# A change to a kernel

A Trainium2 kernel in Tile. Each change is traced through the code before it is run; then its result is given, and at the end why.

## The inputs

From the reference program:

~~~python
D_MODEL = 1024
BATCH = 1
SEQ = 2048
DEPTH = 1
CHUNK = 64
N_LEFT_CHUNKS = 8
BAND = (N_LEFT_CHUNKS + 1) * CHUNK
ATT_HEADS = 8
ATT_HEAD_DIM = 64
D_ATT = ATT_HEADS * ATT_HEAD_DIM
D_CONV = D_MODEL // 2
CONV_WIDTH = 3
MAX_REL = 128
N_REL = 2 * MAX_REL + 1
EPS = 1e-6
NEG_BIG = -1e30
IN_SIZES = (D_ATT, D_ATT, D_ATT, D_ATT, D_CONV, D_CONV, D_CONV, D_CONV, D_MODEL, D_MODEL)
IN_COLS = sum(IN_SIZES)
IN_SPLITS = tuple(int(s) for s in np.cumsum(IN_SIZES)[:-1])
kernel_name = "hybrid_chunk_attn_shortconv_gated_block"
_drawn_inputs = setup_inputs
def setup_inputs(seed: int = 0) -> dict:
    key = jax.random.key(seed)
    ks = jax.random.split(key, 12)
    f32 = jnp.float32
    x = jax.random.normal(ks[0], (BATCH, SEQ, D_MODEL), f32)
    norm_g = 1.0 + 0.05 * jax.random.normal(ks[1], (DEPTH, D_MODEL), f32)
    w_in = jax.random.normal(ks[2], (DEPTH, D_MODEL, IN_COLS), f32) * D_MODEL ** -0.5
    rel_bias = 0.2 * jax.random.normal(ks[3], (DEPTH, ATT_HEADS, N_REL), f32)
    w_att_out = jax.random.normal(ks[4], (DEPTH, D_ATT, D_MODEL), f32) * D_ATT ** -0.5
    conv_w = jax.random.normal(ks[5], (DEPTH, CONV_WIDTH, D_CONV), f32) * CONV_WIDTH ** -0.5
    conv_b = 0.02 * jax.random.normal(ks[6], (DEPTH, D_CONV), f32)
    w_conv_out = jax.random.normal(ks[7], (DEPTH, D_CONV, D_MODEL), f32) * D_CONV ** -0.5
    w_out = jax.random.normal(ks[8], (DEPTH, D_MODEL, D_MODEL), f32) * D_MODEL ** -0.5
    final_norm_g = 1.0 + 0.05 * jax.random.normal(ks[9], (D_MODEL,), f32)
    return {"x": x, "norm_g": norm_g, "w_in": w_in, "rel_bias": rel_bias,
            "w_att_out": w_att_out, "conv_w": conv_w, "conv_b": conv_b,
            "w_conv_out": w_conv_out, "w_out": w_out, "final_norm_g": final_norm_g}
def setup_inputs(seed=0):
    import zlib
    import numpy as np
    out = dict(_drawn_inputs(seed))
    spreads = {}
    factors = {'rel_bias': 8.0, 'conv_b': 8.0}
    for name, (base, spread) in spreads.items():
        noise = np.random.default_rng([zlib.crc32(name.encode()), seed]).standard_normal(out[name].shape)
        drawn = base * np.exp(spread * noise) if base else spread * noise
        out[name] = __import__('jax').numpy.asarray(drawn.astype(out[name].dtype))
    for name, factor in factors.items():
        out[name] = (out[name] * factor).astype(out[name].dtype)
    return out
~~~

## The kernel

This version passes the check below.

~~~python
from contextlib import ExitStack
import concourse.bass as bass
import concourse.tile as tile
from concourse import mybir
from concourse.masks import make_identity
from concourse._compat import with_exitstack
F32 = mybir.dt.float32
F32R = mybir.dt.float32r
I32 = mybir.dt.int32
AF = mybir.ActivationFunctionType
ALU = mybir.AluOpType
PSUM = bass.MemoryType.PSUM
DRAM = bass.MemoryType.DRAM
P = 128
D_MODEL = 1024
SEQ = 2048
KT = D_MODEL // P
T = 1024
NH = SEQ // T
CH = 512
NCH = T // CH
HEADS = 8
DH = 64
HALO = 512
G = T // P
WIN = 640
MASKED = -8e30
LAG = 2
EPS = 1e-6
@with_exitstack
def block_kernel(ctx, tc, xT, wt, wy, wo, bias, ng, fg, cw, cb, outT):
    nc = tc.nc
    pool = lambda name, bufs=1, **k: ctx.enter_context(tc.tile_pool(name=name, bufs=bufs, **k))
    const = pool("const")
    hp = pool("hp", 2 * KT)
    rawp = pool("rawp", 2)
    wp = pool("wp", 2)
    tp = pool("tp", 4)
    small = pool("small", 3)
    dram = pool("dram", 1, space=DRAM)
    ps_d = pool("ps_d", 3, space=PSUM)
    ps_s = pool("ps_s", 1, space=PSUM)
    ps_t = pool("ps_t", 1, space=PSUM)
    ps_m = pool("ps_m", 1, space=PSUM)
    ident = const.tile([P, P], F32, name="ident")
    make_identity(nc, ident)
    ones = const.tile([P, 2], F32, name="ones")
    nc.vector.memset(ones, 1.0)
    ng_sb = const.tile([P, KT], F32, name="ng_sb")
    nc.sync.dma_start(ng_sb, ng)
    fg_sb = const.tile([P, KT], F32, name="fg_sb")
    nc.sync.dma_start(fg_sb, fg)
    cw_sb = const.tile([P, 4, 3], F32, name="cw_sb")
    nc.sync.dma_start(cw_sb, cw)
    cb_sb = const.tile([P, 4], F32, name="cb_sb")
    nc.sync.dma_start(cb_sb, cb)
    edge = const.tile([P, 4, 2], F32, name="edge")
    nc.vector.memset(edge, 0.0)
    k_halo = [dram.tile([P, HALO], F32, name=f"k_halo{h}") for h in range(HEADS)]
    v_d = [dram.tile([P, G, HEADS, P], F32, name=f"v{i}") for i in range(NH)]
    gate_d = [[dram.tile([P, T], F32, name=f"gate{i}_{d}") for d in range(KT)] for i in range(2)]
    mid_d = [dram.tile([P, T], F32, name=f"mid{c}") for c in range(8)]
    def rms_rows(sacc, lo, hi, rb):
        n = (hi - lo) // P
        ss = ps_m.tile([P, CH], F32, tag="m", name="ss")
        for j in range(n):
            nc.tensor.matmul(ss[:, 2 * j:2 * j + 2], lhsT=sacc[:, lo + j * P:lo + (j + 1) * P], rhs=ones, start=True, stop=True)
        v = small.tile([P, n], F32, name="rv", tag="rv")
        nc.vector.tensor_scalar(v, ss[:, 0:2 * n:2], 1.0 / D_MODEL, EPS, op0=ALU.mult, op1=ALU.add)
        y = small.tile([P, n], F32, name="ry", tag="ry")
        nc.vector.tensor_single_scalar(y.bitcast(I32), v.bitcast(I32), 1, op=ALU.logical_shift_right)
        nc.vector.tensor_scalar(y.bitcast(I32), y.bitcast(I32), -1, 0x5F3759DF, op0=ALU.mult, op1=ALU.add)
        a = small.tile([P, n], F32, name="ra", tag="ra")
        for _ in range(4):
            nc.vector.tensor_mul(a, y, y)
            nc.vector.scalar_tensor_tensor(a, a, -0.5, v, op0=ALU.mult, op1=ALU.mult)
            nc.vector.scalar_tensor_tensor(y, a, 1.5, y, op0=ALU.add, op1=ALU.mult)
        out = ps_m.tile([P, CH], F32, tag="m", name="rb")
        for j in range(n):
            nc.tensor.transpose(out=out[:, j * P:(j + 1) * P], in_=y[:, j:j + 1].to_broadcast([P, P]), identity=ident)
        nc.scalar.copy(rb[:, lo:hi], out[:, :hi - lo])
        return y
    def load_x(half):
        hi = [hp.tile([P, T], F32R, tag="h", name=f"hhi{half}_{k}") for k in range(KT)]
        lo = [hp.tile([P, T], F32R, tag="h", name=f"hlo{half}_{k}") for k in range(KT)]
        sacc = tp.tile([P, T], F32, tag="t", name="sacc")
        rb = tp.tile([P, T], F32, tag="rb", name="rb", bufs=1)
        ry = tp.tile([P, G], F32, tag="ry", name="ryh", bufs=2)
        hT = (hi, lo, rb, ry)
        for c in range(NCH):
            cs = slice(c * CH, (c + 1) * CH)
            for k in range(KT):
                xr = tp.tile([P, CH], F32, tag="x", name="xr", bufs=3)
                nc.sync.dma_start(xr, xT[half, k, :, cs])
                nc.scalar.activation(hi[k][:, cs], xr, AF.Identity, scale=ng_sb[:, k:k + 1])
                nc.vector.scalar_tensor_tensor(lo[k][:, cs], xr, ng_sb[:, k:k + 1], hi[k][:, cs].bitcast(F32), op0=ALU.mult, op1=ALU.subtract)
                if k == 0:
                    nc.scalar.activation(sacc[:, cs], xr, AF.Square)
                else:
                    nc.scalar.activation(xr, xr, AF.Square)
                    nc.vector.tensor_add(sacc[:, cs], sacc[:, cs], xr)
                yield hT
            y = rms_rows(sacc, c * CH, (c + 1) * CH, rb)
            nc.vector.tensor_copy(ry[:, c * CH // P:(c + 1) * CH // P], y)
            yield hT
    def split_w(src, own=False):
        raw = rawp.tile([P, KT, P], F32, tag="raw", name="wraw")
        nc.sync.dma_start(raw, src)
        if own:
            hi = hp.tile([P, KT, P], F32R, tag="h", name="wohi")
            lo = hp.tile([P, KT, P], F32R, tag="h", name="wolo")
        else:
            hi = wp.tile([P, KT, P], F32R, tag="whi", name="whi")
            lo = wp.tile([P, KT, P], F32R, tag="wlo", name="wlo")
        nc.scalar.copy(hi, raw)
        nc.vector.tensor_sub(lo, raw, hi.bitcast(F32))
        return hi, lo
    def dense(w, rhs, cs, k0=0, nk=KT):
        whi, wlo = w
        rhi, rlo = rhs
        bank = ps_d.tile([P, CH], F32, tag="d", name="ps_d")
        ps = bank[:, :cs.stop - cs.start]
        for k in range(nk):
            nc.tensor.matmul(ps, lhsT=whi[:, k0 + k, :], rhs=rhi[k][:, cs], start=(k == 0), stop=False)
            nc.tensor.matmul(ps, lhsT=whi[:, k0 + k, :], rhs=rlo[k][:, cs], start=False, stop=False)
            nc.tensor.matmul(ps, lhsT=wlo[:, k0 + k, :], rhs=rhi[k][:, cs], start=False, stop=(k == nk - 1))
        return ps
    def phase_m(half, hT, ab):
        heads = {}
        pairs = {}
        conv = {}
        hi_lo, rb, ry = hT[:2], hT[2], hT[3]
        pt = [[ab.tile([P, KT, 2 * P], F32R, name=f"pt{i}{s}", bufs=1, tag=f"pt{i}{s}") for s in "hl"] for i in range(2)]
        def scaled(ps, c):
            t = tp.tile([P, CH], F32, tag="x", name="sc", bufs=3)
            nc.vector.tensor_mul(t, ps, rb[:, c * CH:(c + 1) * CH])
            return t
        def values():
            for pr in range(4):
                raw = rawp.tile([P, KT, P], F32, tag="raw", name="wraw")
                nc.sync.dma_start(raw, wt[8 + pr])
                wh, wl = (t[:, :, (pr % 2) * P:(pr % 2 + 1) * P] for t in pt[pr // 2])
                nc.scalar.copy(wh, raw)
                nc.vector.tensor_sub(wl, raw, wh.bitcast(F32))
            for b in range(G):
                ts = slice(b * P, (b + 1) * P)
                ps = ps_d.tile([P, CH], F32, tag="d", name="ps_v")
                for i in range(2):
                    for k in range(KT):
                        h, l = hT[0][k][:, ts], hT[1][k][:, ts]
                        for n, (x, w) in enumerate(((h, pt[i][0]), (h, pt[i][1]), (l, pt[i][0]))):
                            nc.tensor.matmul(ps[:, 2 * P * i:2 * P * (i + 1)], lhsT=x, rhs=w[:, k, :], start=(k == 0 and n == 0), stop=(k == KT - 1 and n == 2))
                st = tp.tile([P, HEADS, P], F32R, tag="t", name="vst")
                src = ps.rearrange("p (h d) -> p h d", d=DH)
                nc.scalar.activation(st[:, :, 0:DH], src, AF.Identity, scale=ry[:, b:b + 1])
                nc.vector.scalar_tensor_tensor(st[:, :, DH:P], src, ry[:, b:b + 1], st[:, :, 0:DH].bitcast(F32), op0=ALU.mult, op1=ALU.subtract)
                nc.sync.dma_start(v_d[half][:, b, :, :], st.bitcast(F32))
            for i in range(2):
                for t in pt[i]:
                    nc.gpsimd.memset(t[:, 0:6, :].bitcast(F32), 0.0)
        def ev_qk(h):
            q1 = ab.tile([P, T], F32R, tag="q1", name="q1", bufs=2)
            q2 = ab.tile([P, T], F32R, tag="q2", name="q2", bufs=2)
            kk = ab.tile([P, HALO + T], F32R, tag="kk", name="kk", bufs=2)
            bs = ab.tile([P, WIN], F32, tag="bs", name="bs", bufs=2)
            vv = ab.tile([P, (HALO + T) // P, P], F32R, tag="vv", name="vv", bufs=2)
            heads[h] = (q1, q2, kk, bs, vv)
            nc.sync.dma_start(bs, bias[h])
            nc.vector.tensor_scalar_mul(bs, bs, 8.0)
            nc.vector.memset(bs[0:64, 576:640], MASKED)
            nc.vector.memset(bs[64:128, 0:64], MASKED)
            if half:
                nc.sync.dma_start(kk[:, :HALO].bitcast(F32), k_halo[h])
            def ev(ps, c):
                cs = slice(c * CH, (c + 1) * CH)
                ks = slice(HALO + c * CH, HALO + (c + 1) * CH)
                ps = scaled(ps, c)
                nc.scalar.copy(q1[0:64, cs], ps[0:64])
                nc.vector.tensor_sub(q1[64:128, cs], ps[0:64], q1[0:64, cs].bitcast(F32))
                nc.scalar.copy(q2[64:128, cs], ps[0:64])
                nc.vector.tensor_sub(q2[0:64, cs], ps[0:64], q1[0:64, cs].bitcast(F32))
                nc.scalar.copy(kk[64:128, ks], ps[64:128])
                nc.vector.tensor_sub(kk[0:64, ks], ps[64:128], kk[64:128, ks].bitcast(F32))
                if c == NCH - 1 and half < NH - 1:
                    nc.sync.dma_start(k_halo[h], kk[:, T:T + HALO].bitcast(F32))
            return ev
        def load_v(h):
            vv = heads[h][4]
            nb = HALO // P
            if half:
                nc.sync.dma_start(vv[:, :nb, :].bitcast(F32), v_d[half - 1][:, G - nb:, h, :])
            nc.sync.dma_start(vv[:, nb:, :].bitcast(F32), v_d[half][:, :, h, :])
        def ev_z(pr):
            zs = ab.tile([P, T], F32, tag="zs", name="zs", bufs=2)
            pairs[pr] = zs
            def ev(ps, c):
                cs = slice(c * CH, (c + 1) * CH)
                ps = scaled(ps, c)
                nc.scalar.activation(zs[:, cs], ps, AF.Tanh, scale=0.5)
                nc.vector.scalar_tensor_tensor(zs[:, cs], zs[:, cs], 1.0, ps, op0=ALU.add, op1=ALU.mult)
            return ev
        def ev_gate(i, d):
            def ev(ps, c):
                t = scaled(ps, c)
                nc.scalar.activation(t, t, AF.Tanh, scale=0.5)
                nc.sync.dma_start(gate_d[i][d][:, c * CH:(c + 1) * CH], t)
            return ev
        def ev_c(b):
            gcs = tp.tile([P, T], F32, tag="t", name="gcs")
            conv[b] = [gcs]
            def ev(ps, c):
                nc.vector.tensor_mul(gcs[:, c * CH:(c + 1) * CH], ps, rb[:, c * CH:(c + 1) * CH])
            return ev
        def ev_u(b):
            a = conv[b][0]
            v = tp.tile([P, T], F32, tag="t", name="cv")
            conv[b] += [v]
            def ev(ps, c):
                lo, hi = c * CH, (c + 1) * CH
                nc.vector.tensor_mul(a[:, lo:hi], ps, a[:, lo:hi])
                nc.vector.tensor_mul(a[:, lo:hi], a[:, lo:hi], rb[:, lo:hi])
                w = [cw_sb[:, b, i:i + 1] for i in range(3)]
                nc.vector.tensor_scalar(v[:, lo:hi], a[:, lo:hi], w[2], cb_sb[:, b:b + 1], op0=ALU.mult, op1=ALU.add)
                for s in (1, 2):
                    n = s if c == 0 else 0
                    nc.vector.scalar_tensor_tensor(v[:, lo + n:hi], a[:, lo + n - s:hi - s], w[2 - s], v[:, lo + n:hi], op0=ALU.mult, op1=ALU.add)
                    if n:
                        nc.vector.scalar_tensor_tensor(v[:, :n], edge[:, b, 2 - s:2 - s + n], w[2 - s], v[:, :n], op0=ALU.mult, op1=ALU.add)
                if c == NCH - 1:
                    nc.vector.tensor_copy(edge[:, b, :], a[:, T - 2:T])
            return ev
        def ev_b(b):
            def ev(ps, c):
                cs = slice(c * CH, (c + 1) * CH)
                v = conv[b][1]
                nc.vector.tensor_mul(v[:, cs], ps, v[:, cs])
                nc.vector.tensor_mul(v[:, cs], v[:, cs], rb[:, cs])
            return ev
        def ev_zc(b):
            def ev(ps, c):
                cs = slice(c * CH, (c + 1) * CH)
                v = conv[b][1]
                ps = scaled(ps, c)
                z = tp.tile([P, CH], F32, tag="x", name="zct", bufs=3)
                nc.scalar.activation(z, ps, AF.Tanh, scale=0.5)
                nc.vector.scalar_tensor_tensor(z, z, 1.0, ps, op0=ALU.add, op1=ALU.mult)
                nc.vector.tensor_mul(v[:, cs], v[:, cs], z)
                nc.sync.dma_start(mid_d[4 + b][:, cs], v[:, cs])
            return ev
        def att_s(h, g):
            q1, q2, kk, bs, _ = heads[h]
            nb = 5 if half else min(5, g + 1)
            n = nb * P
            k1 = HALO + (g + 1) * P
            ps = ps_s.tile([P, 2, CH], F32, tag="s", name="ps_s")
            parts = [(0, n)] if nb < 5 else [(0, WIN // 2), (1, WIN // 2)]
            for i, m in parts:
                for j, q in enumerate((q1, q2)):
                    nc.tensor.matmul(ps[:, i, :m], lhsT=q[:, g * P:(g + 1) * P], rhs=kk[:, k1 - n + i * m:k1 - n + (i + 1) * m], start=(j == 0), stop=(j == 1))
            if nb < 5:
                view, bv = ps[:, 0, :n], bs[:, WIN - n:]
            else:
                view, bv = ps[:, :, :WIN // 2], bs.rearrange("p (i m) -> p i m", i=2)
            nmax = small.tile([P, 1], F32, tag="nmax", name="nmax")
            nc.vector.tensor_tensor_reduce(out=view, in0=view, in1=bv, scale=-0.125, scalar=3.0e38, op0=ALU.add, op1=ALU.min, accum_out=nmax)
            pr = ab.tile([P, WIN], F32, tag="pr", name="pr", bufs=2)
            rs = small.tile([P, 1], F32, tag="rs", name="rs")
            out = pr[:, :n] if nb < 5 else pr.rearrange("p (i m) -> p i m", i=2)
            nc.scalar.activation(out, view, AF.Exp, bias=nmax, scale=-1.0, accum_out=rs)
            nc.vector.reciprocal(rs, rs)
            nc.vector.tensor_scalar_mul(pr[:, :n], pr[:, :n], rs)
            return pr, nb
        def att_t(h, g, pr, nb):
            hi, lo = pt[(g // 2) % 2]
            n = nb * P
            ps = ps_t.tile([P, 2 * CH], F32, tag="t", name="ps_t")
            for j in range(nb):
                nc.tensor.transpose(out=ps[:, j * P:(j + 1) * P], in_=pr[:, j * P:(j + 1) * P], identity=ident)
            o = g % 2
            js = slice(5 - nb + o, 5 + o)
            qs = slice(o * P, (o + 1) * P)
            src = ps[:, :n].rearrange("p (j q) -> p j q", q=P)
            nc.scalar.copy(hi[:, js, qs], src)
            nc.vector.tensor_sub(lo[:, js, qs], src, hi[:, js, qs].bitcast(F32))
        def att_v(h, g):
            hi, lo = pt[(g // 2) % 2]
            vs, zs = heads[h][4], pairs[h // 2]
            o = h % 2
            rows = slice(o * DH, (o + 1) * DH)
            cs = slice((g - 1) * P, (g + 1) * P)
            ps = ps_m.tile([P, 2 * P], F32, tag="m", name="po")
            base = HALO // P + g - 5
            js = [j for j in range(6) if half or base + j >= HALO // P]
            for i, j in enumerate(js):
                for s in (hi, lo):
                    nc.tensor.matmul(ps, lhsT=vs[:, base + j, :], rhs=s[:, j, :], start=(i == 0 and s is hi), stop=(i == len(js) - 1 and s is lo))
            tmp = small.tile([P, 2 * P], F32, tag="otmp", name="otmp", bufs=2)
            nc.scalar.copy(tmp[rows], ps[DH:P])
            nc.vector.tensor_add(tmp[rows], ps[0:DH], tmp[rows])
            nc.vector.tensor_mul(zs[rows, cs], tmp[rows], zs[rows, cs])
            if o == 1 and g == G - 1:
                nc.sync.dma_start(mid_d[h // 2], zs)
        qk, zz = 0, 12
        tB, tC, tU, tZ, gA, gC = 16, 20, 24, 28, 32, 40
        fill = []
        for b in range(4):
            fill += [(gA + 2 * b, lambda b=b: ev_gate(0, 2 * b)), (gC + 2 * b, lambda b=b: ev_gate(1, 2 * b)), (tC + b, lambda b=b: ev_c(b)), (tU + b, lambda b=b: ev_u(b)),
                     (gA + 2 * b + 1, lambda b=b: ev_gate(0, 2 * b + 1)), (gC + 2 * b + 1, lambda b=b: ev_gate(1, 2 * b + 1)), (tB + b, lambda b=b: ev_b(b)), (tZ + b, lambda b=b: ev_zc(b))]
        order = []
        def take(n):
            for _ in range(n):
                if fill:
                    order.append((*fill.pop(0), None))
        def head(h):
            order.append((qk + h, lambda: ev_qk(h), None))
            if h == 0:
                order.append((None, None, None))
            if h % 2 == 0:
                order.append((zz + h // 2, lambda: ev_z(h // 2), h))
            else:
                order[-1] = (*order[-1][:2], h)
        take(2)
        head(0)
        for h in range(HEADS):
            if h + 1 < HEADS:
                head(h + 1)
            take([5, 3, 5, 3, 5, 3, 3, 3][h])
        take(99)
        state = {}
        def stage(i):
            u = i - 2
            if u >= 0 and u % G % 2 == 1:
                att_v(u // G, u % G)
            if i - 1 >= 0 and i - 1 < HEADS * G:
                att_t((i - 1) // G, (i - 1) % G, *state.pop(i - 1))
            if i < HEADS * G:
                if i % G == 0:
                    load_v(i // G)
                state[i] = att_s(i // G, i % G)
        total = HEADS * G + 2
        done = 0
        ready = []
        start_at = None
        nchunks = sum(1 for o in order if o[0] is not None) * NCH
        tiles = [o[0] for o in order if o[0] is not None]
        w = split_w(wt[tiles[0]])
        n = 0
        i = 0
        for ti, mk, marks in order:
            if ti is None:
                values()
                continue
            i += 1
            nw = split_w(wt[tiles[i]]) if i < len(tiles) else None
            ev = mk()
            for c in range(NCH):
                ps = dense(w, hi_lo, slice(c * CH, (c + 1) * CH))
                ev(ps, c)
                n += 1
                avail = sum(1 for a in ready if a + LAG <= n) * G
                if avail == HEADS * G:
                    avail = total
                if avail and start_at is None:
                    start_at = n
                if start_at is not None:
                    want = (n - start_at) * total / (nchunks - start_at - 2)
                    while done < avail and done < want:
                        stage(done)
                        done += 1
            if marks is not None:
                ready.append(n)
            w = nw
        while done < total:
            stage(done)
            done += 1
    def phase_c(half, cd):
        w = split_w(wy[0])
        mids = [None] * 8
        for n, i in enumerate((4, 5, 6, 7, 0, 1, 2, 3)):
            if n < 3:
                raw = tp.tile([P, T], F32, tag="t", name="mraw")
            else:
                raw = rawp.tile([P, T], F32, tag="raw", name="mraw")
            nc.sync.dma_start(raw, mid_d[i])
            hi = hp.tile([P, T], F32R, tag="h", name=f"mh{half}_{i}")
            lo = hp.tile([P, T], F32R, tag="h", name=f"ml{half}_{i}")
            for c in range(NCH):
                cs = slice(c * CH, (c + 1) * CH)
                nc.scalar.copy(hi[:, cs], raw[:, cs])
                nc.vector.tensor_sub(lo[:, cs], raw[:, cs], hi[:, cs].bitcast(F32))
            mids[i] = hi, lo
        his, los = [m[0] for m in mids], [m[1] for m in mids]
        out = []
        for d in range(KT):
            nw = split_w(wy[d + 1]) if d + 1 < KT else None
            mh = cd.tile([P, T], F32R, tag="mh", name="mmh", bufs=KT)
            ml = cd.tile([P, T], F32R, tag="ml", name="mml", bufs=KT)
            out.append((mh, ml))
            for c in range(NCH):
                cs = slice(c * CH, (c + 1) * CH)
                t = []
                for i in range(2):
                    g = tp.tile([P, CH], F32, tag="x", name=f"gl{i}", bufs=3)
                    nc.sync.dma_start(g, gate_d[i][d][:, cs])
                    t.append(g)
                for i in (1, 0):
                    ps = dense(w, (his[4 * i:4 * i + 4], los[4 * i:4 * i + 4]), cs, 4 * i, 4)
                    nc.vector.scalar_tensor_tensor(t[i], t[i], 1.0, ps, op0=ALU.add, op1=ALU.mult)
                nc.vector.tensor_add(t[0], t[0], t[1])
                nc.scalar.copy(mh[:, cs], t[0])
                nc.vector.tensor_sub(ml[:, cs], t[0], mh[:, cs].bitcast(F32))
            w = nw
        return [m[0] for m in out], [m[1] for m in out]
    def phase_d(half, cd, m, other):
        last = half == NH - 1
        sacc = tp.tile([P, T], F32, tag="t", name="sacc2")
        rb = tp.tile([P, T], F32, tag="t", name="rb2")
        ys = [cd.tile([P, T], F32, tag="y", name="y", bufs=KT - 2) for _ in range(KT - 2)]
        ys += [tp.tile([P, T], F32, tag="t", name="yt") for _ in range(2)]
        def tile_of(e, w, lo, hi):
            cs = slice(lo, hi)
            xr = tp.tile([P, CH], F32, tag="x", name="xr3", bufs=3)[:, :hi - lo]
            nc.sync.dma_start(xr, xT[half, e, :, cs])
            ps = dense(w, m, cs)
            nc.vector.scalar_tensor_tensor(ys[e][:, cs], ps, 0.25, xr, op0=ALU.mult, op1=ALU.add)
            if e == 0:
                nc.scalar.activation(sacc[:, cs], ys[e][:, cs], AF.Square)
            else:
                sq = tp.tile([P, CH], F32, tag="x", name="sq", bufs=3)[:, :hi - lo]
                nc.scalar.activation(sq, ys[e][:, cs], AF.Square)
                nc.vector.tensor_add(sacc[:, cs], sacc[:, cs], sq)
        def finish(lo, hi):
            cs = slice(lo, hi)
            rms_rows(sacc, lo, hi, rb)
            for e in range(KT):
                nc.vector.scalar_tensor_tensor(ys[e][:, cs], ys[e][:, cs], fg_sb[:, e:e + 1], rb[:, cs], op0=ALU.mult, op1=ALU.mult)
                nc.sync.dma_start(outT[e, :, half * T + lo:half * T + hi], ys[e][:, cs])
        w = split_w(wo[0], last)
        if last:
            ws = [w]
            cuts = (0, 512, 768, 1024)
            for i in range(3):
                for e in range(KT):
                    if e + 1 < KT and i == 0:
                        ws.append(split_w(wo[e + 1], True))
                    tile_of(e, ws[e], cuts[i], cuts[i + 1])
                finish(cuts[i], cuts[i + 1])
            return
        for e in range(KT):
            nw = split_w(wo[e + 1]) if e + 1 < KT else None
            for c in range(NCH):
                tile_of(e, w, c * CH, (c + 1) * CH)
                next(other, None)
                next(other, None)
            w = nw
        for _ in other:
            pass
        for c in range(NCH):
            finish(c * CH, (c + 1) * CH)
    steps = load_x(0)
    for hT in steps:
        pass
    for half in range(NH):
        with tc.tile_pool(name=f"ab{half}", bufs=1) as ab:
            phase_m(half, hT, ab)
        with tc.tile_pool(name=f"cd{half}", bufs=1) as cd:
            m = phase_c(half, cd)
            if half + 1 < NH:
                steps = load_x(half + 1)
                hT = next(steps)
            phase_d(half, cd, m, steps)
def kernel(**inputs):
    import numpy as np
    import concourse.bacc as bacc
    from concourse.bass_utils import run_bass_kernel_spmd
    a = {k: np.ascontiguousarray(v) for k, v in inputs.items()}
    w_in = a["w_in"][0]
    att, conv, dm = 512, 512, 1024
    base = np.cumsum([0, att, att, att, att, conv, conv, conv, conv, dm])
    r = np.arange
    cols = [np.concatenate([r(h * DH, (h + 1) * DH), base[1] + r(h * DH, (h + 1) * DH)]) for h in range(HEADS)]
    for i, n in ((2, 4), (3, 4), (4, 4), (5, 4), (6, 4), (7, 4), (8, 8), (9, 8)):
        cols += [base[i] + r(j * P, (j + 1) * P) for j in range(n)]
    def tiles(w):
        k, n = w.shape
        return np.ascontiguousarray(w.reshape(k // P, P, n // P, P).transpose(2, 1, 0, 3))
    q, kk = np.arange(P)[:, None], np.arange(WIN)[None, :]
    idx = np.clip(q + HALO - kk, -128, 128) + 128
    arrays = {
        "xT": np.ascontiguousarray(a["x"][0].T.reshape(KT, P, NH, T).transpose(2, 0, 1, 3)),
        "wt": tiles(w_in[:, np.concatenate(cols)]),
        "wy": np.ascontiguousarray(np.concatenate([tiles(a["w_att_out"][0]), tiles(a["w_conv_out"][0])], axis=2)),
        "wo": tiles(a["w_out"][0]),
        "bias": np.ascontiguousarray(a["rel_bias"][0][:, idx]),
        "ng": np.ascontiguousarray(a["norm_g"][0].reshape(KT, P).T),
        "fg": np.ascontiguousarray(a["final_norm_g"].reshape(KT, P).T),
        "cw": np.ascontiguousarray(a["conv_w"][0].reshape(3, 4, P).transpose(2, 1, 0)),
        "cb": np.ascontiguousarray(a["conv_b"][0].reshape(4, P).T),
    }
    nc = bacc.Bacc("TRN2", target_bir_lowering=False, num_devices=1)
    args = {k: nc.dram_tensor(k, v.shape, F32, kind="ExternalInput").ap() for k, v in arrays.items()}
    outT = nc.dram_tensor("outT", (KT, P, SEQ), F32, kind="ExternalOutput").ap()
    with tile.TileContext(nc) as tc:
        block_kernel(tc, *args.values(), outT)
    res = run_bass_kernel_spmd(nc, [arrays], core_ids=[0])
    got = res.results[0]["outT"]
    return np.ascontiguousarray(got.reshape(D_MODEL, SEQ).T)[None]
~~~

## The check

Each version is built for the chip and then run in the instruction-level simulator with its race detector on. The run must end, and the outputs must be finite and agree with the reference within bounds. A version can fail by a data race, a semaphore race, a deadlock, NaN or inf, wrong values, a read of memory that it has not written, or a refusal by the build. The simulator fills memory that was never written with NaN and refuses most reads of bytes that still belong to an earlier tile. Tile gives a tile its slot at its first write; tiles of one tag take their slots in the order in which the code first writes them, while other ready work may be reordered; a deadlock over slots is found when the kernel is built.

## Change 1, to the kernel above

~~~diff
--- before.py
+++ after.py
@@ -5,6 +5,7 @@
 from concourse.masks import make_identity
 from concourse._compat import with_exitstack
 F32 = mybir.dt.float32
+BF16 = mybir.dt.bfloat16
 F32R = mybir.dt.float32r
 I32 = mybir.dt.int32
 AF = mybir.ActivationFunctionType
@@ -25,7 +26,12 @@
 G = T // P
 WIN = 640
 MASKED = -8e30
+FIRST = 32
 LAG = 2
+WARM = 10
+PAIR = 2
+BACK = 2
+TAIL = 4
 EPS = 1e-6
 @with_exitstack
 def block_kernel(ctx, tc, xT, wt, wy, wo, bias, ng, fg, cw, cb, outT):
@@ -47,40 +53,36 @@
     ones = const.tile([P, 2], F32, name="ones")
     nc.vector.memset(ones, 1.0)
     ng_sb = const.tile([P, KT], F32, name="ng_sb")
-    nc.sync.dma_start(ng_sb, ng)
     fg_sb = const.tile([P, KT], F32, name="fg_sb")
-    nc.sync.dma_start(fg_sb, fg)
     cw_sb = const.tile([P, 4, 3], F32, name="cw_sb")
-    nc.sync.dma_start(cw_sb, cw)
     cb_sb = const.tile([P, 4], F32, name="cb_sb")
-    nc.sync.dma_start(cb_sb, cb)
     edge = const.tile([P, 4, 2], F32, name="edge")
     nc.vector.memset(edge, 0.0)
     k_halo = [dram.tile([P, HALO], F32, name=f"k_halo{h}") for h in range(HEADS)]
     v_d = [dram.tile([P, G, HEADS, P], F32, name=f"v{i}") for i in range(NH)]
     gate_d = [[dram.tile([P, T], F32, name=f"gate{i}_{d}") for d in range(KT)] for i in range(2)]
     mid_d = [dram.tile([P, T], F32, name=f"mid{c}") for c in range(8)]
-    def rms_rows(sacc, lo, hi, rb):
-        n = (hi - lo) // P
+    def rms_rows(sums, n):
+        n //= P
         ss = ps_m.tile([P, CH], F32, tag="m", name="ss")
         for j in range(n):
-            nc.tensor.matmul(ss[:, 2 * j:2 * j + 2], lhsT=sacc[:, lo + j * P:lo + (j + 1) * P], rhs=ones, start=True, stop=True)
+            for i, s in enumerate(sums):
+                nc.tensor.matmul(ss[:, 2 * j:2 * j + 2], lhsT=s[:, j * P:(j + 1) * P], rhs=ones, start=(i == 0), stop=(i == len(sums) - 1))
         v = small.tile([P, n], F32, name="rv", tag="rv")
         nc.vector.tensor_scalar(v, ss[:, 0:2 * n:2], 1.0 / D_MODEL, EPS, op0=ALU.mult, op1=ALU.add)
         y = small.tile([P, n], F32, name="ry", tag="ry")
         nc.vector.tensor_single_scalar(y.bitcast(I32), v.bitcast(I32), 1, op=ALU.logical_shift_right)
         nc.vector.tensor_scalar(y.bitcast(I32), y.bitcast(I32), -1, 0x5F3759DF, op0=ALU.mult, op1=ALU.add)
         a = small.tile([P, n], F32, name="ra", tag="ra")
-        for _ in range(4):
+        for _ in range(3):
             nc.vector.tensor_mul(a, y, y)
             nc.vector.scalar_tensor_tensor(a, a, -0.5, v, op0=ALU.mult, op1=ALU.mult)
             nc.vector.scalar_tensor_tensor(y, a, 1.5, y, op0=ALU.add, op1=ALU.mult)
         out = ps_m.tile([P, CH], F32, tag="m", name="rb")
         for j in range(n):
             nc.tensor.transpose(out=out[:, j * P:(j + 1) * P], in_=y[:, j:j + 1].to_broadcast([P, P]), identity=ident)
-        nc.scalar.copy(rb[:, lo:hi], out[:, :hi - lo])
-        return y
-    def load_x(half):
+        return y, out[:, :n * P]
+    def load_x(half, first=None, wsteps=None):
         hi = [hp.tile([P, T], F32R, tag="h", name=f"hhi{half}_{k}") for k in range(KT)]
         lo = [hp.tile([P, T], F32R, tag="h", name=f"hlo{half}_{k}") for k in range(KT)]
         sacc = tp.tile([P, T], F32, tag="t", name="sacc")
@@ -89,19 +91,37 @@
         hT = (hi, lo, rb, ry)
         for c in range(NCH):
             cs = slice(c * CH, (c + 1) * CH)
-            for k in range(KT):
-                xr = tp.tile([P, CH], F32, tag="x", name="xr", bufs=3)
-                nc.sync.dma_start(xr, xT[half, k, :, cs])
-                nc.scalar.activation(hi[k][:, cs], xr, AF.Identity, scale=ng_sb[:, k:k + 1])
-                nc.vector.scalar_tensor_tensor(lo[k][:, cs], xr, ng_sb[:, k:k + 1], hi[k][:, cs].bitcast(F32), op0=ALU.mult, op1=ALU.subtract)
+            held = []
+            if first is not None and c:
+                for sb, src in ((cw_sb, cw), (cb_sb, cb), (fg_sb, fg)):
+                    nc.sync.dma_start(sb, src)
+            def square(k, xr):
                 if k == 0:
                     nc.scalar.activation(sacc[:, cs], xr, AF.Square)
                 else:
                     nc.scalar.activation(xr, xr, AF.Square)
                     nc.vector.tensor_add(sacc[:, cs], sacc[:, cs], xr)
+            for k in range(KT):
+                if first is not None:
+                    xr = first.tile([P, CH], F32, tag="x0", name="x0", bufs=KT * NCH)
+                else:
+                    xr = tp.tile([P, CH], F32, tag="x", name="xr", bufs=3)
+                nc.sync.dma_start(xr, xT[half, k, :, cs])
+                if first is not None and c == 0 and k % 2 == 0:
+                    next(wsteps)
+                nc.scalar.activation(hi[k][:, cs], xr, AF.Identity, scale=ng_sb[:, k:k + 1])
+                nc.vector.scalar_tensor_tensor(lo[k][:, cs], xr, ng_sb[:, k:k + 1], hi[k][:, cs].bitcast(F32), op0=ALU.mult, op1=ALU.subtract)
+                held.append((k, xr))
+                if first is None:
+                    square(*held.pop())
                 yield hT
-            y = rms_rows(sacc, c * CH, (c + 1) * CH, rb)
+            for k, xr in held:
+                square(k, xr)
+            for _ in range(2):
+                yield hT
+            y, row = rms_rows([sacc[:, cs]], CH)
             nc.vector.tensor_copy(ry[:, c * CH // P:(c + 1) * CH // P], y)
+            nc.scalar.copy(rb[:, cs], row)
             yield hT
     def split_w(src, own=False):
         raw = rawp.tile([P, KT, P], F32, tag="raw", name="wraw")
@@ -115,6 +135,16 @@
         nc.scalar.copy(hi, raw)
         nc.vector.tensor_sub(lo, raw, hi.bitcast(F32))
         return hi, lo
+    def split_w_steps(src, w):
+        raw = rawp.tile([P, KT, P], F32, tag="raw", name="wraw")
+        for k in range(0, KT, 2):
+            ks = slice(k, k + 2)
+            nc.sync.dma_start(raw[:, ks, :], src[:, ks, :])
+            if k == 0:
+                nc.sync.dma_start(ng_sb, ng)
+            nc.scalar.copy(w[0][:, ks, :], raw[:, ks, :])
+            nc.vector.tensor_sub(w[1][:, ks, :], raw[:, ks, :], w[0][:, ks, :].bitcast(F32))
+            yield
     def dense(w, rhs, cs, k0=0, nk=KT):
         whi, wlo = w
         rhi, rlo = rhs
@@ -125,7 +155,7 @@
             nc.tensor.matmul(ps, lhsT=whi[:, k0 + k, :], rhs=rlo[k][:, cs], start=False, stop=False)
             nc.tensor.matmul(ps, lhsT=wlo[:, k0 + k, :], rhs=rhi[k][:, cs], start=False, stop=(k == nk - 1))
         return ps
-    def phase_m(half, hT, ab):
+    def phase_m(half, hT, ab, w):
         heads = {}
         pairs = {}
         conv = {}
@@ -245,7 +275,8 @@
                 nc.scalar.activation(z, ps, AF.Tanh, scale=0.5)
                 nc.vector.scalar_tensor_tensor(z, z, 1.0, ps, op0=ALU.add, op1=ALU.mult)
                 nc.vector.tensor_mul(v[:, cs], v[:, cs], z)
-                nc.sync.dma_start(mid_d[4 + b][:, cs], v[:, cs])
+                if b < 2:
+                    nc.sync.dma_start(mid_d[4 + b][:, cs], v[:, cs])
             return ev
         def att_s(h, g):
             q1, q2, kk, bs, _ = heads[h]
@@ -298,14 +329,16 @@
             nc.scalar.copy(tmp[rows], ps[DH:P])
             nc.vector.tensor_add(tmp[rows], ps[0:DH], tmp[rows])
             nc.vector.tensor_mul(zs[rows, cs], tmp[rows], zs[rows, cs])
-            if o == 1 and g == G - 1:
+            if o == 1 and g == G - 1 and h // 2 < 2:
                 nc.sync.dma_start(mid_d[h // 2], zs)
         qk, zz = 0, 12
         tB, tC, tU, tZ, gA, gC = 16, 20, 24, 28, 32, 40
         fill = []
         for b in range(4):
-            fill += [(gA + 2 * b, lambda b=b: ev_gate(0, 2 * b)), (gC + 2 * b, lambda b=b: ev_gate(1, 2 * b)), (tC + b, lambda b=b: ev_c(b)), (tU + b, lambda b=b: ev_u(b)),
-                     (gA + 2 * b + 1, lambda b=b: ev_gate(0, 2 * b + 1)), (gC + 2 * b + 1, lambda b=b: ev_gate(1, 2 * b + 1)), (tB + b, lambda b=b: ev_b(b)), (tZ + b, lambda b=b: ev_zc(b))]
+            gates = [(gA + 2 * b, lambda b=b: ev_gate(0, 2 * b)), (gC + 2 * b, lambda b=b: ev_gate(1, 2 * b)),
+                     (gA + 2 * b + 1, lambda b=b: ev_gate(0, 2 * b + 1)), (gC + 2 * b + 1, lambda b=b: ev_gate(1, 2 * b + 1))]
+            cv = [(tC + b, lambda b=b: ev_c(b)), (tU + b, lambda b=b: ev_u(b)), (tB + b, lambda b=b: ev_b(b)), (tZ + b, lambda b=b: ev_zc(b))]
+            fill += gates[:2] + cv[:2] + gates[2:] + cv[2:] if b < 3 else cv + gates
         order = []
         def take(n):
             for _ in range(n):
@@ -328,7 +361,7 @@
         take(99)
         state = {}
         def stage(i):
-            u = i - 2
+            u = i - BACK
             if u >= 0 and u % G % 2 == 1:
                 att_v(u // G, u % G)
             if i - 1 >= 0 and i - 1 < HEADS * G:
@@ -337,58 +370,64 @@
                 if i % G == 0:
                     load_v(i // G)
                 state[i] = att_s(i // G, i % G)
-        total = HEADS * G + 2
+        total = HEADS * G + BACK
         done = 0
         ready = []
         start_at = None
         nchunks = sum(1 for o in order if o[0] is not None) * NCH
         tiles = [o[0] for o in order if o[0] is not None]
-        w = split_w(wt[tiles[0]])
         n = 0
         i = 0
-        for ti, mk, marks in order:
-            if ti is None:
+        while order:
+            if order[0][0] is None:
+                order.pop(0)
                 values()
                 continue
-            i += 1
-            nw = split_w(wt[tiles[i]]) if i < len(tiles) else None
-            ev = mk()
+            group = [order.pop(0) for _ in range(PAIR if i == 0 else 1)]
+            ws = [w] + [split_w(wt[tiles[i + j]]) for j in range(1, len(group))]
+            i += len(group)
+            w = split_w(wt[tiles[i]]) if i < len(tiles) else None
+            evs = [mk() for _, mk, _ in group]
             for c in range(NCH):
-                ps = dense(w, hi_lo, slice(c * CH, (c + 1) * CH))
-                ev(ps, c)
-                n += 1
-                avail = sum(1 for a in ready if a + LAG <= n) * G
-                if avail == HEADS * G:
-                    avail = total
-                if avail and start_at is None:
-                    start_at = n
-                if start_at is not None:
-                    want = (n - start_at) * total / (nchunks - start_at - 2)
-                    while done < avail and done < want:
-                        stage(done)
-                        done += 1
-            if marks is not None:
+                for gw, ev in zip(ws, evs):
+                    ev(dense(gw, hi_lo, slice(c * CH, (c + 1) * CH)), c)
+                    n += 1
+                    avail = sum(1 for a in ready if a + LAG <= n) * G
+                    if avail == HEADS * G:
+                        avail = total
+                    if avail and start_at is None:
+                        start_at = n
+                    if start_at is not None:
+                        want = (n - start_at) * total / (nchunks - start_at - TAIL)
+                        while done < avail and done < want:
+                            stage(done)
+                            done += 1
+            if group[-1][2] is not None:
                 ready.append(n)
-            w = nw
         while done < total:
             stage(done)
             done += 1
-    def phase_c(half, cd):
         w = split_w(wy[0])
         mids = [None] * 8
-        for n, i in enumerate((4, 5, 6, 7, 0, 1, 2, 3)):
-            if n < 3:
-                raw = tp.tile([P, T], F32, tag="t", name="mraw")
+        for i in (7, 6, 4, 5, 0, 1, 2, 3):
+            if i in (6, 7):
+                raw = conv[i - 4][1]
+            elif i in (2, 3):
+                raw = pairs[i]
             else:
                 raw = rawp.tile([P, T], F32, tag="raw", name="mraw")
-            nc.sync.dma_start(raw, mid_d[i])
+                nc.sync.dma_start(raw, mid_d[i])
             hi = hp.tile([P, T], F32R, tag="h", name=f"mh{half}_{i}")
             lo = hp.tile([P, T], F32R, tag="h", name=f"ml{half}_{i}")
-            for c in range(NCH):
-                cs = slice(c * CH, (c + 1) * CH)
+            mids[i] = hi, lo, raw
+        for c in range(NCH):
+            cs = slice(c * CH, (c + 1) * CH)
+            for i in (7, 6, 4, 5, 0, 1, 2, 3):
+                hi, lo, raw = mids[i]
                 nc.scalar.copy(hi[:, cs], raw[:, cs])
                 nc.vector.tensor_sub(lo[:, cs], raw[:, cs], hi[:, cs].bitcast(F32))
-            mids[i] = hi, lo
+        return mids, w
+    def phase_c(half, cd, mids, w):
         his, los = [m[0] for m in mids], [m[1] for m in mids]
         out = []
         for d in range(KT):
@@ -414,27 +453,29 @@
     def phase_d(half, cd, m, other):
         last = half == NH - 1
         sacc = tp.tile([P, T], F32, tag="t", name="sacc2")
-        rb = tp.tile([P, T], F32, tag="t", name="rb2")
-        ys = [cd.tile([P, T], F32, tag="y", name="y", bufs=KT - 2) for _ in range(KT - 2)]
-        ys += [tp.tile([P, T], F32, tag="t", name="yt") for _ in range(2)]
+        ys = [cd.tile([P, T], F32, tag="y", name="y", bufs=KT - 3) for _ in range(KT - 3)]
+        ys += [tp.tile([P, T], F32, tag="t", name="yt") for _ in range(3)]
+        for e in range(KT):
+            nc.sync.dma_start(ys[e], xT[half, e])
         def tile_of(e, w, lo, hi):
             cs = slice(lo, hi)
-            xr = tp.tile([P, CH], F32, tag="x", name="xr3", bufs=3)[:, :hi - lo]
-            nc.sync.dma_start(xr, xT[half, e, :, cs])
             ps = dense(w, m, cs)
-            nc.vector.scalar_tensor_tensor(ys[e][:, cs], ps, 0.25, xr, op0=ALU.mult, op1=ALU.add)
+            nc.vector.scalar_tensor_tensor(ys[e][:, cs], ps, 0.25, ys[e][:, cs], op0=ALU.mult, op1=ALU.add)
             if e == 0:
                 nc.scalar.activation(sacc[:, cs], ys[e][:, cs], AF.Square)
-            else:
-                sq = tp.tile([P, CH], F32, tag="x", name="sq", bufs=3)[:, :hi - lo]
-                nc.scalar.activation(sq, ys[e][:, cs], AF.Square)
+                return None
+            sq = tp.tile([P, CH], F32, tag="x", name="sq", bufs=3)[:, :hi - lo]
+            nc.scalar.activation(sq, ys[e][:, cs], AF.Square)
+            if e < KT - 1:
                 nc.vector.tensor_add(sacc[:, cs], sacc[:, cs], sq)
-        def finish(lo, hi):
+            return sq
+        def finish(lo, hi, sq):
             cs = slice(lo, hi)
-            rms_rows(sacc, lo, hi, rb)
+            _, row = rms_rows([sacc[:, cs], sq], hi - lo)
             for e in range(KT):
-                nc.vector.scalar_tensor_tensor(ys[e][:, cs], ys[e][:, cs], fg_sb[:, e:e + 1], rb[:, cs], op0=ALU.mult, op1=ALU.mult)
-                nc.sync.dma_start(outT[e, :, half * T + lo:half * T + hi], ys[e][:, cs])
+                nc.vector.scalar_tensor_tensor(ys[e][:, cs], ys[e][:, cs], fg_sb[:, e:e + 1], row, op0=ALU.mult, op1=ALU.mult)
+                eng = nc.gpsimd if hi == SEQ // NH and last and e % 2 == 0 else nc.sync
+                eng.dma_start(outT[e, :, half * T + lo:half * T + hi], ys[e][:, cs])
         w = split_w(wo[0], last)
         if last:
             ws = [w]
@@ -443,32 +484,41 @@
                 for e in range(KT):
                     if e + 1 < KT and i == 0:
                         ws.append(split_w(wo[e + 1], True))
-                    tile_of(e, ws[e], cuts[i], cuts[i + 1])
-                finish(cuts[i], cuts[i + 1])
+                    sq = tile_of(e, ws[e], cuts[i], cuts[i + 1])
+                finish(cuts[i], cuts[i + 1], sq)
             return
         for e in range(KT):
-            nw = split_w(wo[e + 1]) if e + 1 < KT else None
+            nw = split_w(wo[e + 1] if e + 1 < KT else wt[FIRST])
+            sqs = []
             for c in range(NCH):
-                tile_of(e, w, c * CH, (c + 1) * CH)
+                sqs.append(tile_of(e, w, c * CH, (c + 1) * CH))
                 next(other, None)
                 next(other, None)
             w = nw
         for _ in other:
             pass
         for c in range(NCH):
-            finish(c * CH, (c + 1) * CH)
-    steps = load_x(0)
-    for hT in steps:
-        pass
+            finish(c * CH, (c + 1) * CH, sqs[c])
+        return w
+    w = (wp.tile([P, KT, P], F32R, tag="whi", name="whi"), wp.tile([P, KT, P], F32R, tag="wlo", name="wlo"))
+    with tc.tile_pool(name="first", bufs=1) as first:
+        warm = first.tile([P, CH], BF16, name="warm")
+        nc.vector.memset(warm, 0.0)
+        idle = ps_m.tile([P, CH], F32, tag="m", name="idle")
+        for _ in range(WARM):
+            nc.tensor.matmul(idle, lhsT=warm[:, :P], rhs=warm, start=True, stop=True)
+        for hT in load_x(0, first, split_w_steps(wt[FIRST], w)):
+            pass
     for half in range(NH):
         with tc.tile_pool(name=f"ab{half}", bufs=1) as ab:
-            phase_m(half, hT, ab)
+            mids, w = phase_m(half, hT, ab, w)
         with tc.tile_pool(name=f"cd{half}", bufs=1) as cd:
-            m = phase_c(half, cd)
+            m = phase_c(half, cd, mids, w)
+            steps = None
             if half + 1 < NH:
                 steps = load_x(half + 1)
                 hT = next(steps)
-            phase_d(half, cd, m, steps)
+            w = phase_d(half, cd, m, steps)
 def kernel(**inputs):
     import numpy as np
     import concourse.bacc as bacc
~~~

### Trace

1. Hunks in order.
- Constants `BF16`, `FIRST = 32`, `WARM`, `PAIR = 2`, `BACK = 2`, `TAIL = 4`.
- The loads of `ng_sb`, `fg_sb`, `cw_sb`, `cb_sb` leave the top.
- `rms_rows` accumulates several sums in `ss` (`ps_m`, tag `m`), runs 3 Newton steps and returns the PSUM row.
- `load_x`: pool `first`, tag `x0` with 16 slots, deferred squares, two extra yields per chunk.
- `split_w_steps` splits `wt[FIRST]` in 4 pieces (tag `raw`) and loads `ng_sb`.
- `phase_m` takes `w`; `mid_d` stores for 2, 3, 6, 7 are dropped; `fill` is reordered for b = 3; the first two tiles form a group (tags `whi`, `wlo`).
- The mid split moves into `phase_m`, chunk loop outside (tags `raw`, `h`, `t`, `zs`).
- `phase_d`: `rb2` removed, 5 `y` plus 3 `yt` (tag `t`) preloaded by DMA, last `sq` (tag `x`) passed to `finish`, some stores on GpSimd, prefetch of `wt[FIRST]`.
- Main: warm-up matmuls into `idle`.

2. Constants. Is `ng_sb` written before `scale=ng_sb[:, k:k + 1]`? At c = 0, k = 0, `next(wsteps)` traces `dma_start(ng_sb, ng)` ahead of the activation. `next(wsteps)` runs at k = 0, 2, 4, 6, matching 4 yields, which cover `w` rows 0:8. `cw_sb`, `cb_sb`, `fg_sb` load at c = 1 of half 0, before `ev_u` and `finish` are traced.

3. Warm-up. `warm` is memset, both operands are bf16 in SBUF, and the output is 512 fp32, one bank. Pool `first` holds 16 × 2 KiB + 1 KiB = 33 KiB and closes before `ab0`, whose `pt` and `kk` tags alone take 32 + 12 KiB, so the peak does not move.

4. `rms_rows`. With two sums, j = 0 writes columns 0:2 with start, then accumulates; j = 1 starts on columns 2:4 after group 0 has ended. The Trainium skill, page "PSUM — Partial Sum Buffer", states that a first matmul clears bits and not data, so finished columns survive. Three Newton steps take a seed error near 3.4e-2 to 1.7e-3, 4.5e-6, then fp32 rounding. In `finish` the instruction has one PSUM input, `row`, on VectorE: legal.

5. Grouping. `take(2)` yields tiles 32 and 40, and `FIRST = 32` equals `gA`. `ws = [w, split_w(wt[40])]` fills both `whi` slots; `split_w(wt[0])` wants a third. It waits for tile 32's release, after its c = 1 `dense`, which reads only `w` and `hT`. None of that depends on the third split, so the slot comes free.

6. Mid split. Mids 6, 7 read `conv[2][1]`, `conv[3][1]`; tag `t` then holds `cv`(2), `gcs`(3), `cv`(3), 3 of 4. Mids 2, 3 read `pairs[2]`, `pairs[3]`, the two `zs` slots, inside `ab`. `mid_d` 4, 5, 0, 1 are still stored under `b < 2` and `h // 2 < 2`. Four `mraw` tiles share 2 `raw` slots, written in order 4, 5, 0, 1. Does `mraw`(0) wait on work behind it? It needs `mraw`(4) released, after the c = 0 and c = 1 copies of mid 4. The c = 1 copy is traced after the c = 0 copy of mid 0, but it is a second write to `mh4`, not a first write, so it is ready work that may move ahead. First writes on tag `h` go 7, 6, 4, 5 before 0, and the 16 slots free after the last `dense`. This resolves by reordering.

7. Tag `t` in `phase_d` for half 0; pool `tp` has 4 slots. First writes in code order:
- `hT = next(steps)` runs k = 0 with `first is None`, so `square(*held.pop())` traces `activation(sacc[:, cs], xr, AF.Square)` before the yield: load-`sacc`, slot 1.
- `nc.sync.dma_start(ys[e], xT[half, e])` for e = 5, 6, 7: three `yt`, slots 2, 3, 4.
- `tile_of(0, ...)` writes `sacc2`: the fifth tile.

The earlier version wrote load-`sacc`, `sacc2`, two `yt`, and `rb2` only in `finish`, after the generator was drained. Now `sacc2` must wait for a release. The `yt` tiles are last read by the `outT` stores in `finish`, which need `row`, computed from `sacc2`. Only load-`sacc` can give up a slot, after `rms_rows([sacc[:, cs]], CH)` at c = 1.

8. Can load-`sacc` finish without `sacc2`? Its c = 1 half needs eight `xr` tiles on tag `x`, `bufs=3`, shared with `sq`. `load_x` yields 8 + 2 + 1 = 11 times per chunk. First writes on tag `x`, two `next(other)` per `tile_of`:
- before `phase_d`: `xr` k0
- e0 c0: no `sq`; k1, k2
- e0 c1: no `sq`; k3, k4
- e1 c0: `sq`(1,0); k5, k6
- e1 c1: `sq`(1,1); k7, empty yield
- e2 c0: `sq`(2,0); empty yield, `rms_rows` for c = 0
- e2 c1: `sq`(2,1); c = 1 `xr` k0, k1

Each of these `sq` is last read by `tensor_add(sacc[:, cs], sacc[:, cs], sq)` on `sacc2`, which has no slot. So `sq`(1,0) keeps one slot; k5, k6 pass through the other two; `sq`(1,1) keeps a second; k7 passes through the last; `sq`(2,0) keeps the third. `sq`(2,1) and every c = 1 `xr` are ordered behind and find no slot. The cycle: `sacc2` waits for load-`sacc`'s release, which waits for c = 1 `xr`, which waits for an `x` slot, which waits for the adds into `sacc2`. Every link is a first-write order or a data dependency, so reordering ready work cannot break it.

9. Remaining places. For half 1 `steps = None` and `last` returns before `next(other)`; tag `t` then holds three `yt` and `sacc2`, exactly 4. At e = 7 the two held `sqs` take 2 of 3 `x` slots; the generator has 21 yields left and is drained by e = 5. The GpSimd stores are fp32 SBUF to DRAM with disjoint `outT` slices, and the Trainium skill, page "DMA: Bandwidth & Descriptors", lists DMAs issued from GpSimd as a regular path. `nchunks` is 44 × 2 = 88; `TAIL` only alters pacing, bounded by `done < avail`. Pool `cd` shrinks by 4 KiB.

10. Weighing. Steps 2 to 6 and 9 close; no space or operand refusal shows in the printed lines. The `raw` pressure of step 6 is a possible stall that reordering should clear, and it would fall in the same class if it did not. The slot cycle of steps 7 and 8 holds on every schedule under first-write allocation and arises while the kernel is built, ahead of any simulated read or value. The forecast is a deadlock over tags `t` and `x` in `phase_d` of half 0.

Verdict before the run: it deadlocks (chance of passing: 7 in 100).

### Result

The version deadlocked.

~~~text
DeadlockException: Deadlock detected!
Tile sacc2_6056 (needed by I-6111, InstActivation from kernel.py::465) is waiting for a slot of tag 't' of pool 'tp' (bufs=4); all of that tag's slots are held by sacc_6048, yt_6062, yt_6063, yt_6064.
Tile sq_6333 (needed by I-6334, InstActivation from kernel.py::468) is waiting for a slot of tag 'x' of pool 'tp' (bufs=3); all of that tag's slots are held by sq_6195, sq_6236, sq_6277.
Tile whi_6834 (needed by I-6836, InstTensorCopy from kernel.py::135) is waiting for a slot of tag 'whi' (without tag= or offset=, a tile's tag is its name) of pool 'wp' (bufs=2); all of that tag's slots are held by whi_6668, whi_6828.
Tile wraw_7036 (needed by I-7037, InstDMACopy from kernel.py::171) is waiting for a slot of tag 'raw' of pool 'rawp' (bufs=2); all of that tag's slots are held by wraw_6832, wraw_6954.
If the tiles on a line above must be live at the same time, raise bufs= for their tag or give some of them another tag.
  line 553, in kernel: with tile.TileContext(nc) as tc:
~~~

## Trying a fix

Steps 7 and 8 found this cycle: the first line is `sacc2_6056` behind `sacc_6048` and three `yt`; the second is `sq_6333` behind three `sq` whose adds need it. `sacc2` needs space outside tag `t`; `cd` has the 4 KiB given up by `KT - 3`.

~~~diff
--- before.py
+++ after.py
@@ -453,5 +453,5 @@
     def phase_d(half, cd, m, other):
         last = half == NH - 1
-        sacc = tp.tile([P, T], F32, tag="t", name="sacc2")
+        sacc = cd.tile([P, T], F32, tag="sacc2", name="sacc2")
         ys = [cd.tile([P, T], F32, tag="y", name="y", bufs=KT - 3) for _ in range(KT - 3)]
         ys += [tp.tile([P, T], F32, tag="t", name="yt") for _ in range(3)]
~~~

Tag `t` then holds the `sacc` of `load_x` and three `yt`, four in four slots, so each `sq` is added and freed and the loader gets its `x` slots. Pool `cd` holds 32 + 32 + 20 + 4 = 88 KiB, as in the passing version. At e = 7 the generator is drained, so two held `sq` fit in three slots. The remaining risk is a hidden fault in half 1, where the `raw` waits of step 6 recur; it looks small. Chance of passing: 88 in 100.

The patched version passed the check.

The pass confirms that giving `sacc2` its own space lets the build finish, and that neither the `raw` waits of step 6 nor another hidden fault stops this check; the patched version was not run on a chip. The patch cures the fault and adds no order. It gives up the 4 KiB that the change had taken off pool `cd`, and keeps the early loads of `ys`.

## Why change 1 failed

A tile takes its slot at its first write, and tiles of one tag do so in the order in which the code writes them; both rules come from the check's statement. Before the change, `tile_of` first wrote the two `yt` at e = 6 and 7, after `sacc2`, and `finish` wrote `rb2` only when the generator had been drained and its `sacc` could be released.

On a chip. The build stops while the instructions are being ordered, so no program exists and nothing reaches a chip.

The trace in hindsight. Steps 7 and 8 decided it by the real cause, and the count of 11 yields per chunk, 21 left and drained by e = 5 holds.

One slip in step 6: tag `t` "then holds `cv`(2), `gcs`(3), `cv`(3), 3 of 4". At the mid split `gcs`(3) is past its last read in `ev_u`, so 2 remain live.

Step 6's "This resolves by reordering" rested on scheduler behaviour. The patched version keeps those four `mraw` tiles on 2 slots and the `whi` grouping of step 5, so neither was a second fault in this check.

To carry over. When a change moves a tile's first write earlier, such as a preload by DMA, list the first writes of that tag in code order, including those from an interleaved generator. For each tile beyond `bufs`, check that some holder can be released without it, following the other tags that the release needs.
